# A change to a kernel

A Trainium2 kernel in Tile. Each change is traced through the code before it is run; then its result is given, and at the end why.

## The inputs

From the reference program:

~~~python
D_MODEL = 1024
BATCH = 1
SEQ = 1024
DEPTH = 1
N_MEM = 256
RWKV_HEAD = 64
RWKV_WIDTH = D_MODEL
RWKV_HEADS = RWKV_WIDTH // RWKV_HEAD
DECAY_LORA = 64
AAA_LORA = 64
VRES_LORA = 32
RWKV_GN_EPS = 64e-5
CONV_WIDTH = D_MODEL
CONV_KERNEL = 31
LN_EPS = 1e-5
MEM_HEADS = 4
MEM_WIDTH = D_MODEL
MEM_HEAD_DIM = MEM_WIDTH // MEM_HEADS
N_BRANCH = 3
RMS_EPS = 1e-6
SHIFT_SIZES = (RWKV_WIDTH, RWKV_WIDTH, RWKV_WIDTH, DECAY_LORA, AAA_LORA)
REST_SIZES = (RWKV_WIDTH, 2 * CONV_WIDTH, CONV_WIDTH, MEM_WIDTH, MEM_WIDTH, N_BRANCH * D_MODEL)
RWKV_SHIFT = sum(SHIFT_SIZES)
N_IN = RWKV_SHIFT + sum(REST_SIZES)
_first_inputs = first_inputs
_narrow_inputs = first_inputs
DEPTH_2 = 2
GLA_HEADS = 4
GLA_DK = 32
GLA_DV = 64
GLA_RANK = 16
GLA_GATE_TEMP = 16.0
DIFF_HEADS = 4
DIFF_HD = 64
DIFF_DV = 2 * DIFF_HD
HGRN_HEADS = 4
HGRN_DK = 64
HGRN_DV = 64
CHUNK = 16
Q_BLOCK = 128
ROPE_THETA = 10000.0
EPS = 1e-6
F_FLOOR = 1e-30
GLA_W = GLA_HEADS * GLA_DV
IN_W = sum(IN_SIZES)
def setup_inputs(seed=0):
    out = dict(first_inputs(seed))
    for name, value in second_inputs(seed + 1).items():
        if name != "x":
            out[name + "_2"] = value
    return out
def setup_inputs(seed=0):
    import zlib
    import numpy as np
    out = dict(_drawn_inputs(seed))
    spreads = {}
    factors = {'norm_pre_2': 2.986,
     'norm_post_2': 6.221,
     'gla_wa2_fwd_2': 7.369,
     'gla_ba_fwd_2': 8.0,
     'gla_wa2_bwd_2': 7.09,
     'gla_ba_bwd_2': 8.0,
     'gla_norm_2': 8.0,
     'diff_lq1_2': 8.0,
     'diff_lk1_2': 8.0,
     'diff_lq2_2': 6.663,
     'diff_lk2_2': 8.0,
     'diff_norm_2': 8.0,
     'hgrn_lb_logits_2': 7.618,
     'hgrn_norm_2': 8.0}
    for name, (base, spread) in spreads.items():
        noise = np.random.default_rng([zlib.crc32(name.encode()), seed]).standard_normal(out[name].shape)
        drawn = base * np.exp(spread * noise) if base else spread * noise
        out[name] = __import__('jax').numpy.asarray(drawn.astype(out[name].dtype))
    for name, factor in factors.items():
        out[name] = (out[name] * factor).astype(out[name].dtype)
    return out
~~~

## The kernel

This version passes the check below. Parts that the changes do not touch are left out, as marked.

~~~python
import math
from collections import deque
from contextlib import ExitStack, nullcontext
import numpy as np
import concourse.bass as bass
import concourse.tile as tile
from concourse import mybir
F32 = mybir.dt.float32
R32 = mybir.dt.float32r
BF16 = mybir.dt.bfloat16
U8 = mybir.dt.uint8
AF = mybir.ActivationFunctionType
ALU = mybir.AluOpType
# ... lines 14 to 28 stand in the diff
         ("b_proj_conv", 8), ("g_mem_norm", 8), ("g_final", 8), ("norm_pre_2", 16), ("norm_post_2", 16)]
VOFF, _o = {}, 0
for _n, _w in _VECS:
    VOFF[_n] = _o
# ... lines 33 to 38 left out
def _consts():
    C = {}
    p = np.arange(128)
# ... lines 42 to 55 left out
    C["rst"] = np.tile((t != 0) * 1.0, (128, 8))
    for h in (1, 2, 4, 8, 16, 32):
        C[f"blk{h}"] = ((s[:, None] // (2 * h) == t[None, :] // (2 * h)) & (s[:, None] // h != t[None, :] // h)) * 1.0
    C["eps"] = np.tile(np.array([1e-6, 64e-5, 1e-5, 8 * math.log(2.0), 0, 0, 0, 0]), (128, 1))
# ... lines 60 to 66 left out
NCONST = _o
def _rope():
# ... lines 69 to 71 left out
    p = np.arange(128) % 64
    fr = p % 16 + 16 * (p // 32)
    sg = np.where(p % 32 < 16, -1.0, 1.0)
    return np.ascontiguousarray(np.stack([np.cos(ang)[fr], sg[:, None] * np.sin(ang)[fr]], 1).astype(np.float32))
def pack(inp):
    f = np.ascontiguousarray
    A = {}
    A["consts"] = f(np.concatenate([a for a in _C.values()], axis=1).astype(np.float32))
    A["xT"] = f(inp["x"][0].T.reshape(8, 128, 1024).transpose(1, 0, 2))
    A["memT"] = f(inp["mem"][0].T.reshape(8, 128, 256).transpose(1, 0, 2))
    def ctiles(w):
        n = w.shape[1] // 128
        return f(w.reshape(8, 128, n, 128).transpose(2, 1, 0, 3))
# ... lines 85 to 91 stand in the diff
    cols.append(inp["w_dw"][0].reshape(31, 8, 128).transpose(2, 1, 0).reshape(128, 248))
    gh = (np.array([0, 2, 1, 3])[:, None] * 32 + np.arange(32)[None, :]).reshape(-1)
    cols.append(inp["gla_ba_fwd_2"][:, gh].T)
    cols.append(inp["gla_ba_bwd_2"][:, gh].T)
    cols.append(np.concatenate([inp["gla_norm_2"]] * 2, axis=1).T)
    cols.append(inp["diff_norm_2"].T)
    cols.append(np.concatenate([inp["hgrn_norm_2"]] * 2, axis=1).T)
    cols.append(inp["hgrn_lb_logits_2"].reshape(4, 128).T)
    cols.append(np.concatenate([inp["diff_lq1_2"], inp["diff_lq2_2"]], axis=1).T)
    cols.append(np.concatenate([inp["diff_lk1_2"], inp["diff_lk2_2"]], axis=1).T)
    A["vecs"] = f(np.concatenate(cols, axis=1))
    w2 = inp["w_in_2"]
    rp = np.concatenate([np.arange(0, 16), np.arange(32, 48), np.arange(16, 32), np.arange(48, 64)])
# ... lines 105 to 120 left out
class Stream:
    def __init__(self, tc, items):
        self.tc, self.q, self.g = tc, deque(items), None
    def burst(self, n=1):
        while n and (self.g or self.q):
            if self.g is None:
                self.g = self.q.popleft()()
            if self.g is None or next(self.g, True):
                self.g = None
            else:
                n -= 1
    def feed(self, n, late=0):
        with self.tc.high_priority(offset=-late):
            while n > 0 and (self.g or self.q):
                if self.g is None:
                    self.g = self.q.popleft()()
                for _ in self.g or ():
                    pass
                self.g = None
                n -= 1
    def reach(self, left):
        while len(self.q) > left or (len(self.q) == left and self.g):
            self.burst()
# ... lines 144 to 150 stand in the diff
    def C(self, n):
        o, w = COFF[n]
        return self.const[:, o:o + w]
    def V(self, n, j=0):
        o = VOFF[n] + j
        return self.vecs[:, o:o + 1]
    def act(self, out, in_, func=AF.Copy, **kw):
        with self.tc.issue_after(self.one_table) if self.one_table and func in (AF.Ln, AF.Exp) else nullcontext():
            self.nc.scalar.activation(out=out, in_=in_, func=func, **kw)
    def tt(self, out, a, b, op, eng=None):
        (eng or self.nc.vector).tensor_tensor(out=out, in0=a, in1=b, op=op)
    def mul(self, out, a, b, eng=None):
        self.tt(out, a, b, ALU.mult, eng)
    def stt(self, out, a, s, b, op0, op1):
        self.nc.vector.scalar_tensor_tensor(out=out, in0=a, scalar=s, in1=b, op0=op0, op1=op1)
    def ts(self, out, a, s1, s2, op0=ALU.mult, op1=ALU.add, eng=None):
        (eng or self.nc.vector).tensor_scalar(out=out, in0=a, scalar1=s1, scalar2=s2, op0=op0, op1=op1)
    def lo(self, out, src, hi, eng=None):
        self.tt(out, src, hi.bitcast(F32), ALU.subtract, eng)
    def put(self, o, sl, src, eng=None):
        self.act(o[0][:, sl], src)
        self.lo(o[1][:, sl], src, o[0][:, sl], eng)
    def wtile(self, src, ks=range(8), keep=None):
# ... lines 174 to 185 left out
    def mm3(self, ps, w, act, sl, ks=range(8), ends=None):
        first, last = (0, 7) if ends is None else ends
        for k in ks:
            (hi, lo), (ah, al) = w[k], act[k]
            for i, (l, r) in enumerate(((hi, ah), (hi, al), (lo, ah))):
                self.mm(ps, l, r[:, sl], k == first and i == 0, k == last and i == 2)
# ... lines 192 to 194 left out
    def mm(self, out, lhsT, rhs, start=True, stop=True):
        self.pin(self.nc.tensor.matmul(out, lhsT=lhsT, rhs=rhs, start=start, stop=stop))
    def tr(self, out, in_):
        self.pin(self.nc.tensor.transpose(out, in_, self.C("ident")))
    def mm2(self, out, lhsT, rhs, start=True, stop=True):
        for h in HEADS:
            self.mm(out[h], lhsT[h], rhs[h], start, stop)
    def build(self, upto=("rwkv", "comb", "layer0", "out0", "layer1", "out1")):
        nc, tc = self.nc, self.tc
        with ExitStack() as es:
            self.cp = es.enter_context(self.tpool(name="cp", bufs=1))
            self.wp = es.enter_context(self.tpool(name="wp", bufs=3))
            self.dr = es.enter_context(self.tpool(name="dr", bufs=1, space=DRAM))
            self.const = self.cp.tile([128, NCONST], F32, name="const")
            nc.sync.dma_start(out=self.const, in_=self.A["consts"])
            self.vecs = self.cp.tile([128, NVEC], F32, name="vecs")
            nc.sync.dma_start(out=self.vecs, in_=self.A["vecs"])
            for n in ("d_rwkv", "d_x", "d_y"):
                setattr(self, n, self.dr.tile([8, 128, 1024], F32, name=n))
            self.stg = es.enter_context(self.tpool(name="st", bufs=3))
            self.omu = self.derived("mu_shift", 0, 25, -1.0, 1.0)
            self.hw0 = self.derived("w0", 0, 16, 0.5, 0.0)
# ... lines 217 to 224 stand in the diff
                if "rwkv" in upto:
                    self.rwkv()
                if "comb" in upto:
                    self.combine()
# ... lines 229 to 233 left out
    def start(self, main):
        nc = self.nc
        with (self.tpool(name="nx", bufs=1) as p, self.tpool(name="nxp", bufs=1, space=PSUM) as pp,
              self.tpool(name="nxm", bufs=1, side="right") as pr, self.tpool(name="nxq", bufs=2, space=PSUM) as pm):
# ... lines 238 to 241 left out
            for k in range(8):
# ... lines 243 to 245 left out
                sq = p.tile([128, 1024], F32, tag="sq", bufs=2, name="sq")
                self.act(sq, x, AF.Square)
                for h, sl in self.halves():
                    self.mm(ss[h], self.C("ones"), sq[:, sl], k == 0, k == 7)
            rs = p.tile([128, 1024], F32, name="rs")
            for h, sl in self.halves():
                self.act(rs[:, sl], ss[h], AF.Ln, bias=self.eps(0), scale=1.0 / 1024)
            self.act(rs, rs, AF.Exp, scale=-0.5)
            self.one_table = None
            for h, sl in self.halves():
                for k in range(8):
                    t = xs[k][:, sl]
                    self.stt(t, t, self.V("g_norm", k), rs[:, sl], ALU.mult, ALU.mult)
# ... lines 259 to 268 stand in the diff
        return t
    def eps(self, i):
        o, _ = COFF["eps"]
        return self.const[:, o + i:o + i + 1]
    def spill(self, name):
# ... lines 274 to 287 stand in the diff
                self.nc.sync.dma_start(out=dst[:, sl], in_=t)
            yield
    def staged(self):
        return self.stg.tile([128, 512], F32, tag="st", name="st")
    def p_shift(self, j, dst=None, out=None):
        mu, om = self.V("mu_shift", j), self.omu[:, j:j + 1]
        last = self.stg.tile([128, 1], F32, tag="last", name="last", bufs=2)
        def evac(h, sl, ps):
            t = self.staged() if out is None else out[:, sl]
            self.act(t, ps, scale=om)
            self.stt(t[:, 1:512], ps[:, 0:511], mu, t[:, 1:512], ALU.mult, ALU.add)
# ... lines 299 to 304 left out
    def p_silu(self, w, dst):
        def evac(h, sl, ps):
            t = self.staged()
            self.act(t, ps, AF.Tanh, scale=0.5)
            self.stt(t, t, 1.0, ps, ALU.add, ALU.mult)
            return t
        return self.project(w, evac, dst)
    def p_silu_le(self, w, dst, halves=(0, 1)):
        def evac(h, sl, ps):
# ... lines 314 to 316 left out
            self.act(t, t, AF.Ln, bias=self.C("ones")[:, 0:1])
            self.stt(t, ps, 0.0, t, ALU.min, ALU.subtract)
            self.act(t, t, AF.Exp)
# ... lines 320 to 331 stand in the diff
        def evac(h, sl, ps):
            x, sw = self.staged(), self.staged()
            self.act(x, ps, scale=scale)
            self.nc.vector.stream_shuffle(out=sw, in_=x, mask=[(i + 16) % 32 for i in range(32)])
            self.mul(sw, sw, self.rot[1][:, sl], eng=self.nc.gpsimd)
            self.mul(x, x, self.rot[0][:, sl], eng=self.nc.gpsimd)
            self.tt(x, x, sw, ALU.add)
            return x
        return self.project(w, evac, dst)
    def p_glu(self, i, dst):
        ts = []
        def gate(h, sl, ps):
            t = self.staged()
            self.act(t, ps, AF.Tanh, scale=0.5, bias=self.hbg[:, i:i + 1])
            self.ts(t, t, 0.5, 0.5)
            ts.append(t)
        def evac(h, sl, ps):
            self.stt(ts[h], ps, self.V("b_glu", i), ts[h], ALU.add, ALU.mult)
# ... lines 350 to 429 stand in the diff
        src = self.D[f"u{i}"]
        if h == 0:
            nc.gpsimd.memset(u[:, 0:30], 0.0)
            nc.sync.dma_start(out=u[:, 30:542], in_=src[:, 0:512])
            self.spill(f"uc{i}")
        else:
            nc.sync.dma_start(out=u, in_=src[:, 482:1024])
        acc = p1.tile([128, 512], F32, tag="uacc", name="uacc")
        self.act(acc, u[:, 0:512], AF.Identity, scale=self.V("w_dw", 31 * i), bias=self.V("b_dw", i))
        acg = p1.tile([128, 512], F32, tag="uacg", name="acg")
        for j in range(31 - GT, 31):
            t = acg if j == 31 - GT else p1.tile([128, 512], F32, tag="ut", name="ut")
            self.ts(t, u[:, j:j + 512], self.V("w_dw", 31 * i + j), None, ALU.mult, ALU.bypass, eng=nc.gpsimd)
            if t is not acg:
# ... lines 444 to 449 stand in the diff
        yield lambda: self.p_shift(24, self.spill("lora"))
        for pr in range(8):
# ... lines 452 to 481 stand in the diff
        c = f32("c")
        nc.vector.tensor_tensor_scan(out=c, data0=self.C("rst"), data1=sg, initial=0.0, op0=ALU.mult, op1=ALU.add)
        E1 = p1.tile([128, 8, 65], F32, tag="E1", name="E1")
        ecm = p2.tile([128, 8], F32, tag="ecm", name="ecm")
        c3 = ch(c)
# ... lines 487 to 492 stand in the diff
        ei = d
        self.act(ei, d, AF.Exp, scale=KAP)
# ... lines 495 to 580 stand in the diff
                self.mm2(xps[:, 256 + i * 64:256 + i * 64 + 64], bk[:, 1, i], Vst[:, n])
                self.mm2(yvp[:, i * 64:i * 64 + 64], Vst[:, n], MM[:, i, 1])
# ... lines 583 to 596 stand in the diff
        nc.vector.tensor_copy(out=T16, in_=self.C("i16").rearrange("p (o c) -> p o c", o=1).to_broadcast([128, 8, 16]))
        for s in range(15):
            w = 15 - s
            B = p2.tile([128, 8, 16], F32, tag="B", name="B")
            nc.vector.stream_shuffle(out=B[:, :, 0:w], in_=N16[:, :, s + 1:16], mask=[s] * 16 + [16 + s] * 16)
# ... lines 602 to 640 stand in the diff
            S = S1
        for n in range(8):
            q, i = divmod(n, 4)
            AR, X, gKV = U["AR"][q][:, i], U["X"][q][:, i], U["KV"][q][:, i]
            if n % 2 == 0:
                c2 = self.chp.tile([128, 2, 256], F32, tag="ch", name="ch")
# ... lines 647 to 672 stand in the diff
    def unit_post(self, U):
        pr, sl, bv, ys = U["pr"], U["sl"], U["bv"], U["ys"]
        f32 = lambda tag, pool: pool.tile([128, 512], F32, tag=tag, name=tag)
        sq = f32("xc", self.rp)
# ... lines 677 to 682 stand in the diff
        self.act(ys, ys, AF.Identity, scale=self.V("gn_g", pr), bias=self.V("gn_b", pr))
        self.tt(bv, bv, ys, ALU.add)
        g = f32("xc", self.rp)
        self.nc.sync.dma_start(out=g, in_=self.D[f"g{pr}"][:, sl])
        self.stt(bv, bv, 0.5, g, ALU.mult, ALU.mult)
        if pr == 7:
            self.put(self.hT[pr], sl, bv)
        else:
            self.nc.sync.dma_start(out=self.d_rwkv[pr, :, sl], in_=bv)
    def halves(self):
        return [(h, slice(h * 512, h * 512 + 512)) for h in range(2)]
    def split_in(self, src, o, sl):
# ... lines 695 to 706 left out
        for h, sl in self.halves():
# ... lines 708 to 731 left out
        for _ in self.branch_tile(*args):
            pass
    def combine(self):
        nc, tc = self.nc, self.tc
        with ExitStack() as es:
            ob = es.enter_context(self.tpool(name="ob", bufs=1, side="right"))
            self.fl = es.enter_context(self.tpool(name="bfl", bufs=2, space=PSUM))
            OB = [(ob.tile([128, 1024], R32, name=f"oh{j}"), ob.tile([128, 1024], R32, name=f"ol{j}")) for j in range(8)]
            with self.tpool(name="b2", bufs=2) as p2:
# ... lines 741 to 746 left out
                fill = Stream(tc, [lambda j=j: self.branch_tile(p2, 1, j, OB, self.A["w_proj_conv"], None) for j in range(8)])
# ... lines 748 to 757 left out
    def mem_norm(self, pr, p, pp):
# ... lines 759 to 763 left out
        sq = p.tile([128, 8, 256], F32, name="msq")
# ... lines 765 to 769 left out
        self.act(rs, rs, AF.Exp, scale=-0.5)
# ... lines 771 to 775 left out
    def mem_kv(self, i, mT, pp):
        j, v = divmod(i, 2)
        hd, e = divmod(j, 2)
        for n, shape in (f"mk{j}", [128, 256]), (f"mv{hd}", [128, 2, 256]):
            if n not in self.D:
                self.D[n] = self.dr.tile(shape, F32, name=n)
        w = self.wtile(self.A["w_mem_kv"][8 * v + j])
        ps = pp.tile([128, 512], F32, tag="mp", name="ps")
# ... lines 784 to 788 left out
        if v:
            tp = pp.tile([128, 512], F32, tag="mt", name="tp")
# ... lines 791 to 799 left out
    def mem(self, pool, O, burst, start):
        nc = self.nc
        p1, p2 = pool("m1", 1), pool("m2", 2)
        mmp, scp, ptp = pool("mmm", 2, space=PSUM), pool("msc", 2, space=PSUM), pool("mpt", 2, space=PSUM)
# ... lines 804 to 846 left out
        def split(pt):
            PT = []
# ... lines 849 to 854 left out
        def values(hd, sl, vm, PT):
            for e in range(2):
                t = self.staged()
                nc.sync.dma_start(out=t, in_=self.D[f"mg{2 * hd + e}"][:, sl])
                ap = mmp.tile([128, 512], F32, tag="mm", name="ap")
                es_ = slice(e * 128, e * 128 + 128)
                n = 0
                for m in range(2):
                    for l, r in ((0, 0), (0, 1), (1, 0)):
                        self.mm(ap, vm[:, l, m, es_], PT[m][r], n == 0, n == 5)
                        n += 1
                self.stt(t, ap, 0.5, t, ALU.mult, ALU.mult)
                self.put(O[2 * hd + e], sl, t)
        turns, outs = deque(), deque()
        self.pinned = True
        for i in range(32 + 3):
            if i < 32:
                hd, h, tt = i // 8, i // 4 % 2, i % 4
# ... lines 873 to 890 left out
        self.pinned = False
    def conv_ln(self, cl, sp):
# ... lines 893 to 895 left out
        for h, sl in self.halves():
            U, acc = [], f32("acc")
# ... lines 898 to 908 left out
            for j in range(8):
                self.tt(U[j], U[j], mean, ALU.subtract)
                sq = acc if j == 0 else f32("sq", bufs=2)
# ... lines 912 to 930 left out
    def boundary(self, p2, sp, wout, Y, T, l, wk=None):
# ... lines 932 to 937 left out
        for t0, t1 in ((0, 512), (512, 1024)) if l != 1 else CUT:
# ... lines 939 to 941 left out
            for j in range(8):
# ... lines 943 to 960 left out
                for i in range(2 if l is None else 1):
                    sq = acc[i] if j == 0 else tile_("sq")
# ... lines 963 to 965 left out
            def rstd(a, name, scale=None):
# ... lines 967 to 969 left out
                src = st
                if scale is not None:
                    self.mul(r, st, scale)
                    self.mul(r, r, scale)
                    src = r
# ... lines 975 to 984 left out
            else:
                a = tile_("acc1", bufs=1) if l == 0 else None
                for j in range(8):
# ... lines 988 to 993 left out
                    if l == 0:
                        sq = a if j == 0 else tile_("sq")
# ... lines 996 to 1013 left out
    def layer_stream(self, l):
        W = self.A["w_in_2"][l]
        P = lambda j, n, **kw: lambda **hs: self.p_func(W[j], self.spill(f"{n}_{l}"), **kw, **hs)
        S = lambda j, n: lambda **hs: self.p_silu_le(W[j], self.spill(f"{n}_{l}"), **hs)
# ... lines 1018 to 1027 left out
        for hd in range(4):
            for n, j, sc in (("q", DQ, 0.125), ("k", DK, 1.0)):
                yield lambda j=j + hd, n=f"d{hd}{n}_{l}", sc=sc: self.p_rope(W[j], self.spill(n), sc)
            yield P(DV + hd, f"d{hd}v")
    def load(self, pool, name, sl=slice(0, 1024), tag=None):
        t = pool.tile([128, sl.stop - sl.start], F32, tag=tag or name, name="ld")
        self.nc.sync.dma_start(out=t, in_=self.D[name][:, sl])
        return t
# ... lines 1036 to 1056 left out
        self.act(r, st, AF.Ln, scale=inv, bias=self.eps(0))
        self.act(r, r, AF.Exp, scale=-0.5)
# ... lines 1059 to 1065 left out
        self.one_table = ld.ins
# ... lines 1067 to 1088 left out
        for h, sl in self.halves():
            x = self.diff_load(f"{hd}v", l, sl)
            tp = psum.tile([128, 512], F32, tag=tag, name="tp")
# ... lines 1092 to 1146 left out
                D = p2.tile([128, 4, 8], F32, tag="D", name="D")
# ... lines 1148 to 1182 left out
    def p_ga(self, l, halves=(0, 1)):
# ... lines 1184 to 1188 left out
        r3 = raw[:, 0:256].rearrange("p (k c) -> p k c", k=8)
# ... lines 1190 to 1193 left out
        dst = [self.spill(f"s0z{d}_{l}") for d in range(2)]
# ... lines 1195 to 1226 left out
            def burst():
                if next(count) % SKIP:
                    stream.burst()
# ... lines 1230 to 1262 left out
        rows = [self.dr.tile([128, 512], F32, name=f"sv{n}_{l}") for n in range(8)]
        self.D[f"sv_{l}"] = rows
        def tile(n):
            ts_ = slice(n * 128, n * 128 + 128)
            ps = self.fl.tile([128, 512], F32, tag="fl", name="ps")
            for k in range(8):
                (hi, lo), (ah, al) = w[k], self.hT[k]
                for i, (a, b) in enumerate(((ah, hi), (al, hi), (ah, lo))):
                    self.mm(ps, a[:, ts_], b, k == 0 and i == 0, k == 7 and i == 2)
                if k == 3:
                    yield
            t = self.staged()
            self.act(t, ps)
            nc.sync.dma_start(out=rows[n], in_=t)
            yield
# ... lines 1278 to 1281 left out
        self.act(e, e, AF.Exp, scale=-1.0)
        self.act(e, e, AF.Ln, bias=self.C("ones")[:, 0:1])
        return e
    def scan_prep(self, i, l, lb):
# ... lines 1286 to 1292 left out
        I = dict(i=i, G=G, cells=[(slice(64 * e + g * dk, 64 * e + g * dk + dk), e, g) for g in range(G) for e in range(2)])
# ... lines 1294 to 1311 left out
        I.update(q=ld("q", 4), k=k, g=g)
# ... lines 1313 to 1335 left out
    def scan_levels(self, I, burst):
        nc = self.nc
        p1, p2 = self.s1, self.s2
        G, cells, q, (kf, kb), (gf, gb) = I["G"], I["cells"], I["q"], I["k"], I["g"]
        T = lambda tag, pool: pool.tile([128, 1024], F32, tag=tag, name=tag)
        AT = [T(f"AT{g}", p1) for g in range(G)]
# ... lines 1342 to 1386 left out
        I.update(AT=AT, tots=tots)
    def scan_out(self, I, l, nw, burst):
        nc = self.nc
        p1, p2 = self.s1, self.s2
# ... lines 1391 to 1463 left out
    arrays, aps = {}, {}
    for name, a in packed.items():
        arrays[f"in_{name}_dram"] = a
        aps[name] = nc.dram_tensor(f"in_{name}_dram", a.shape, mybir.dt.from_np(a.dtype), kind="ExternalInput").ap()
# ... lines 1468 to 1473 left out
~~~

## The check

Each version is built for the chip and then run in the instruction-level simulator with its race detector on. The run must end, and the outputs must be finite and agree with the reference within bounds. A version can fail by a data race, a semaphore race, a deadlock, NaN or inf, wrong values, a read of memory that it has not written, or a refusal by the build. The simulator fills memory that was never written with NaN and refuses most reads of bytes that still belong to an earlier tile. Tile gives a tile its slot at its first write; tiles of one tag take their slots in the order in which the code first writes them, while other ready work may be reordered; a deadlock over slots is found when the kernel is built. The race detector takes semaphore waits and drains, with what follows from them, as order. Queue order serves between TensorE's matmuls and transposes, except in the row-tile case below; on another engine it does not order a compute instruction's write after an earlier compute instruction's read, whatever the distance. It also counts as data races, when nothing orders them, two engines on one PSUM bank and 32-partition quadrant, reads included; two matmuls from different row tiles of one tiling mode into one bank and quadrant; and two Pool instructions in which different Q7 cores both read or both write the same 16 partitions, the cores being counted from each operand's start partition. A wait on an engine's compute instruction covers its earlier compute instructions. Most reads of SBUF or PSUM bytes last written under another tensor's name are refused, padding included.

## Change 1, to the kernel above

~~~diff
--- before.py
+++ after.py
@@ -14,15 +14,17 @@
 AX = mybir.AxisListType
 PSUM = bass.MemoryType.PSUM
 DRAM = bass.MemoryType.DRAM
-LATE = 100
 PREP = 200
-KV, MB, TAIL, U0, HB = 4, 2, 5, 13, 1
+KV, MB = 4, 2
+STEPS, LEAD = 24, 9
 FIRST, SKIP, PV = 6, 14, 5
 RL, CUT = 2, ((0, 512), (512, 768), (768, 1024))
 GT = 11
 NEED = 10
 LAST = (0, 1, 6, 7, 2, 3, 4, 5)
 HEADS = (slice(0, 64), slice(64, 128))
+GRAM = (1, 0, 0, 1, 1, 1, 1, 1, 1, 1, 1, 1, 1, 1, 1, 1, 1, 0, 1, 0, 1, 0, 1, 0)
+PREP_AT = (9, 11, 13, 15, 17, 19)
 KAP = math.exp(-0.5)
 _VECS = [("g_norm", 8), ("mu_shift", 25), ("w0", 8), ("a0", 8), ("k_k", 8), ("k_a", 8), ("r_k", 8),
          ("gn_g", 8), ("gn_b", 8), ("b_glu", 16), ("b_dw", 8), ("ln_g", 8), ("ln_b", 8),
@@ -85,7 +87,10 @@
     A["w_in"] = ctiles(inp["w_in"][0])
     for n in ("w_proj_rwkv", "w_proj_conv", "w_proj_mem", "w_out", "w_mem_kv"):
         A[n] = ctiles(inp[n][0])
-    A["w_up"] = f(np.concatenate([inp["w_decay_up"][0], inp["w_aaa_up"][0]], axis=0))
+    up = np.zeros((128, 8, 2, 128), np.float32)
+    up[0:64, :, 0] = inp["w_decay_up"][0].reshape(64, 8, 128)
+    up[64:128, :, 1] = inp["w_aaa_up"][0].reshape(64, 8, 128)
+    A["w_up"] = f(up.reshape(128, 2048))
     cols = []
     for n, w in _VECS:
         cols.append(inp[n].reshape(w, 128).T)
@@ -144,7 +149,7 @@
 class Kern:
     def __init__(self, tc, A, out):
         self.tc, self.nc, self.A, self.out = tc, tc.nc, A, out
-        self.pinned, self.one_table, self.wlo_g = False, None, False
+        self.pinned, self.one_table, self.wlo_g, self.step = False, None, False, 4
         self.D = {}
     def tpool(self, **kw):
         return self.tc.tile_pool(reuse_waits="tile", **kw)
@@ -217,8 +222,6 @@
             self.oka = self.derived("k_a", 0, 8, -1.0, 1.0)
             self.hbg = self.derived("b_glu", 8, 8, 0.5, 0.0)
             self.hln = self.derived("ln_g", 0, 16, 0.5, 0.0)
-            self.z16 = self.cp.tile([1, 128], BF16, name="z16")
-            nc.vector.memset(self.z16, 0.0)
             with self.tpool(name="hp", bufs=1) as hp:
                 self.hT = [(hp.tile([128, 1024], R32, name=f"hh{k}"), hp.tile([128, 1024], R32, name=f"hl{k}"))
                            for k in range(8)]
@@ -259,10 +262,12 @@
                     self.put(self.hT[k], sl, t, nc.vector if h else nc.gpsimd)
             kv = Stream(self.tc, [lambda j=j: self.mem_kv(j, mT, pm) for j in range(16)])
             kv.feed(KV)
+            n = 0
             while kv.q:
                 main.feed(1)
                 kv.feed(2)
-            main.feed(17 - (17 - KV) // 2)
+                n += 1
+            main.feed(LEAD - n)
     def derived(self, name, j, n, a, b):
         t, o = self.cp.tile([128, n], F32, name="c_" + name), VOFF[name] + j
         self.ts(t, self.vecs[:, o:o + n], a, b)
@@ -274,14 +279,14 @@
         if name not in self.D:
             self.D[name] = self.dr.tile([128, 1024], F32, name=name)
         return self.D[name]
-    def project(self, wsrc, evac, dst=None, halves=(0, 1), step=4):
+    def project(self, wsrc, evac, dst=None, halves=(0, 1)):
         w = self.wtile(wsrc)
         for h in halves:
             sl = slice(h * 512, h * 512 + 512)
             ps = self.fl.tile([128, 512], F32, tag="fl", name="ps")
-            for k in range(0, 8, step):
-                self.mm3(ps, w, self.hT, sl, range(k, k + step))
-                if k + step < 8:
+            for k in range(0, 8, self.step):
+                self.mm3(ps, w, self.hT, sl, range(k, k + self.step))
+                if k + self.step < 8:
                     yield
             t = evac(h, sl, ps)
             if dst is not None:
@@ -320,12 +325,12 @@
             self.mul(t, t, ps)
             return t
         return self.project(w, evac, dst, halves)
-    def p_func(self, w, dst, func=AF.Copy, halves=(0, 1), step=4, **kw):
+    def p_func(self, w, dst, func=AF.Copy, halves=(0, 1), **kw):
         def evac(h, sl, ps):
             t = self.staged()
             self.act(t, ps, func, **kw)
             return t
-        return self.project(w, evac, dst, halves, step)
+        return self.project(w, evac, dst, halves)
     def p_rope(self, w, dst, scale):
         if self.rot is None:
             self.rot = self.rope(self.s1, ("Vst1", "AT1"))
@@ -350,80 +355,101 @@
             return ts[h]
         yield from self.project(self.A["w_in"][41 + i], gate)
         yield from self.project(self.A["w_in"][33 + i], evac, dst)
+        self.tap_q += [self.taps(i, h) for h in range(2)]
     def rwkv(self):
         nc, tc = self.nc, self.tc
         with ExitStack() as es, ExitStack() as es1:
             pool = lambda n, b, **kw: es.enter_context(self.tpool(name=n, bufs=b, **kw))
             self.fl = pool("fl", 2, space=PSUM)
-            main, fill = Stream(tc, self.rwkv_stream()), Stream(tc, self.rwkv_fillers())
-            FILL = len(fill.q)
-            self.start(main)
+            dense, bursts = self.rwkv_dense()
+            self.start(dense)
             p1 = self.r1 = es1.enter_context(self.tpool(name="r1", bufs=1, side="right"))
             p2, p3, p4 = self.r2, self.r3, self.r4 = pool("r2", 2), pool("r3", 3), pool("r4", 4)
             self.rp = pool("rp", 1)
             self.mmp, self.tp, self.gp, self.chp, self.yp = (
                 pool("mmp", 1, space=PSUM), pool("tp", 2, space=PSUM), pool("gp", 1, space=PSUM),
                 pool("chp", 1, space=PSUM), pool("yp", 1, space=PSUM))
-            self.L2 = [p1.tile([128, 4, 64], F32, name=f"l2{i}") for i in range(2)]
-            for t in self.L2:
-                nc.gpsimd.memset(t, 0.0)
-            self.wlo_g = True
-            units = [self.unit_prep(0)]
-            self.unit_gram(units[0])
-            units.append(self.unit_prep(1))
-            for u in range(16):
-                self.pinned = u >= U0
-                self.unit_chain(units[u], None if u % 2 == 0 else units[u - 1]["S"], (lambda: fill.burst(HB)) if u >= U0 else lambda: None)
-                self.pinned = False
-                if u == 14:
-                    self.unit_out(units[14])
-                    self.unit_gram(units[15])
-                    continue
-                if u < 15:
-                    self.unit_gram(units[u + 1])
-                if u < 14:
-                    units.append(self.unit_prep(u + 2))
-                self.unit_out(units[u])
-                if u < 14:
-                    self.unit_post(units[u])
-                    main.feed(2)
-                    fill.feed(len(fill.q) - TAIL - (FILL - TAIL) * (13 - u) // 14)
-            while len(fill.q) > 2 or fill.g:
-                fill.burst()
+            self.L2 = p1.tile([128, 8, 64], F32, name="l2")
+            nc.gpsimd.memset(self.L2, 0.0)
+            self.wlo_g, self.step = True, 2
+            self.pinned = True
+            units = [dict(pr=u // 2, sl=slice(u % 2 * 512, u % 2 * 512 + 512)) for u in range(16)]
+            self.tap_q, taken = deque(), 0
+            for _ in self.lead_in(units):
+                dense.burst(2)
+                taken += 2
+            left = bursts - taken
+            for u, U in enumerate(units):
+                chain = self.unit_chain(U, None if u % 2 == 0 else units[u - 1]["S"])
+                gram = self.unit_gram(units[u + 1]) if u < 15 else iter(())
+                prep = self.unit_prep(units[u + 2]) if u < 14 else iter(())
+                late = self.unit_prep_end(units[u + 1]) if 1 <= u < 15 else iter(())
+                post = self.unit_post(units[u - 1]) if 1 <= u < 15 else iter(())
+                for s in range(STEPS):
+                    next(chain, None)
+                    if GRAM[s]:
+                        for _ in range(GRAM[s]):
+                            next(gram, None)
+                    if s < 3:
+                        next(late, None)
+                    if s in (1, 3):
+                        next(post, None)
+                    if s in PREP_AT:
+                        next(prep, None)
+                    self.next_tap()
+                    done = left * (u * STEPS + s) // (16 * STEPS)
+                    dense.burst(left * (u * STEPS + s + 1) // (16 * STEPS) - done)
+                for g in (chain, gram, prep):
+                    for _ in g:
+                        pass
+                self.unit_out(U)
+            while self.tap_q:
+                self.next_tap()
+            self.pinned = False
+            while len(dense.q) > 2 or dense.g:
+                dense.burst()
             for h in range(2):
-                for f in fill.q:
+                for f in dense.q:
                     for _ in f(halves=(h,)):
                         pass
-                self.unit_post(units[14 + h])
+                for _ in self.unit_post(units[14 + h]):
+                    pass
                 sl = slice(h * 512, h * 512 + 512)
                 for j in range(7):
                     r = p2.tile([128, 512], F32, tag="krv"[j % 3], name="ri")
                     nc.sync.dma_start(out=r, in_=self.d_rwkv[j, :, sl])
                     self.put(self.hT[j], sl, r)
-            self.wlo_g = False
+            self.wlo_g, self.step = False, 4
             es1.close()
             with self.tpool(name="cl", bufs=1, side="right") as cl:
                 self.conv_ln(cl, self.tp)
+    def rwkv_dense(self):
+        q, n = [], 0
+        main, fill = list(self.rwkv_stream()), list(self.rwkv_fillers())
+        q += main[:LEAD]
+        main = main[LEAD:]
+        for u in range(16):
+            q += main[2 * u:2 * u + 2]
+            q += fill[len(fill) * u // 16:len(fill) * (u + 1) // 16]
+        q += main[32:]
+        return Stream(self.tc, q), 8 * (97 - LEAD - 2)
     def rwkv_fillers(self):
         for i in range(8):
             yield lambda i=i: self.p_glu(i, self.spill(f"u{i}"))
-            if i:
-                for h in range(2):
-                    yield lambda i=i, h=h: self.taps(i - 1, h)
             if i < 4:
                 for j in (2 * i, 2 * i + 1):
                     yield lambda j=j: self.p_func(self.A["w_in"][57 + j], self.spill(f"q{j}"), scale=1.0 / 16)
             else:
                 for j in (2 * i - 8, 2 * i - 7):
                     yield lambda j=j: self.p_silu(self.A["w_in"][65 + j], self.spill(f"mg{j}"))
-        for h in range(2):
-            yield lambda h=h: self.taps(7, h)
         for j in range(8):
             yield lambda j=j: self.p_silu(self.A["w_in"][49 + j], self.spill(f"cg{j}"))
         for b in range(3):
             for j in range(8):
-                yield lambda j=8 * b + j, **hs: self.p_func(self.A["w_in"][73 + j], self.spill(f"y{j}"), AF.Tanh, step=1,
-                                                            scale=0.5, **hs)
+                yield lambda j=8 * b + j, **hs: self.p_func(self.A["w_in"][73 + j], self.spill(f"y{j}"), AF.Tanh, scale=0.5, **hs)
+    def next_tap(self):
+        while self.tap_q and next(self.tap_q[0], True):
+            self.tap_q.popleft()
     def taps(self, i, h):
         nc, p1 = self.nc, self.r1
         u = p1.tile([128, 542], F32, tag="uh", name="uh")
@@ -444,6 +470,7 @@
                 self.tt(acg, acg, t, ALU.add, eng=nc.gpsimd)
         for j in range(1, 31 - GT):
             self.stt(acc, u[:, j:j + 512], self.V("w_dw", 31 * i + j), acc, ALU.mult, ALU.add)
+            yield False
         self.tt(acc, acc, acg, ALU.add)
         nc.sync.dma_start(out=self.D[f"uc{i}"][:, h * 512:h * 512 + 512], in_=acc)
     def rwkv_stream(self):
@@ -452,30 +479,41 @@
             for n, j in (("k", 8), ("r", 0), ("v", 16)):
                 yield lambda n=n, j=j, pr=pr: self.p_shift(j + pr, self.spill(f"{n}{pr}"))
             yield lambda pr=pr: self.p_silu(self.A["w_in"][25 + pr], self.spill(f"g{pr}"))
-    def unit_prep(self, u):
+    def lead_in(self, units):
+        yield from self.unit_prep(units[0])
+        yield from self.unit_prep_end(units[0])
+        prep = self.unit_prep(units[1])
+        for n, _ in enumerate(self.unit_gram(units[0])):
+            if n > 6:
+                next(prep, None)
+            yield
+        for _ in prep:
+            yield
+        yield from self.unit_prep_end(units[1])
+    def unit_prep(self, U):
         nc = self.nc
-        pr, hf = divmod(u, 2)
-        sl = slice(hf * 512, hf * 512 + 512)
+        pr, sl = U["pr"], U["sl"]
         p1, p2, p4, mmp, tp = self.r1, self.r2, self.r4, self.mmp, self.tp
         f32 = lambda tag, pool=p1: pool.tile([128, 512], F32, tag=tag, name=tag)
         ch = lambda t: t.rearrange("p (n c) -> p n c", c=64)
-        U = dict(pr=pr, sl=sl)
         def load(tag, src, pool=p2):
             t = f32(tag, pool)
             nc.sync.dma_start(out=t, in_=src[:, sl])
             return t
         k, r, v = (load(n, self.D[f"{n}{pr}"]) for n in ("k", "r", "v"))
-        lx = load("lx", self.D["lora"], p1)
+        lx = load("sq", self.D["lora"], p1)
         self.act(lx[0:64], lx[0:64], AF.Tanh)
-        wup = p2.tile([128, 128], F32, tag="wup", name="wup")
-        nc.sync.dma_start(out=wup, in_=self.A["w_up"][:, pr * 128:pr * 128 + 128])
+        wup = p2.tile([128, 256], F32, tag="wup", name="wup")
+        nc.sync.dma_start(out=wup, in_=self.A["w_up"][:, pr * 256:pr * 256 + 256])
         zps = mmp.tile([128, 512], F32, tag="mm", name="zps")
-        self.mm(zps, wup[0:64], lx[0:64])
+        self.mm(zps, wup[:, 0:128], lx)
+        yield
         sg = f32("sg")
         self.act(sg, zps, AF.Tanh, bias=self.hw0[:, pr:pr + 1], scale=0.5)
         self.ts(sg, sg, 0.5, 0.5)
         aps = mmp.tile([128, 512], F32, tag="mm", name="aps")
-        self.mm(aps, wup[64:128], lx[64:128])
+        self.mm(aps, wup[:, 128:256], lx)
+        yield
         av = f32("av")
         self.act(av, aps, AF.Tanh, bias=self.hw0[:, 8 + pr:9 + pr], scale=0.5)
         self.ts(av, av, 0.5, 0.5)
@@ -487,6 +525,7 @@
         cm = c3[:, :, 31:32]
         d = sg
         self.tt(ch(d), c3, cm.to_broadcast([128, 8, 64]), ALU.subtract)
+        yield
         self.act(E1[:, :, 1:65], ch(d), AF.Exp, scale=-KAP)
         self.act(E1[:, :, 0:1], cm, AF.Exp, scale=KAP)
         self.act(ecm.rearrange("p (n o) -> p n o", o=1), cm, AF.Exp, scale=-KAP)
@@ -495,86 +534,98 @@
         gN = p2.tile([128, 8], F32, tag="gN", name="gN")
         self.mul(gN[:, 0:7], E1[:, 0:7, 64], ecm[:, 1:8])
         nc.vector.tensor_copy(out=gN[:, 7:8], in_=E1[:, 7, 64:65])
+        yield
         sq = f32("sq")
         self.act(sq, k, AF.Square, scale=self.V("k_k", pr))
         nps = mmp.tile([128, 512], F32, tag="mm", name="nps")
         self.mm(nps, self.C("bones"), sq)
+        yield
         ri = sq
         self.ts(ri, nps, 1e-24, None, op0=ALU.max, op1=ALU.bypass)
         self.act(ri, ri, AF.Ln, scale=2.0 ** 16)
         self.act(ri, ri, AF.Exp, scale=-0.5, bias=self.eps(3))
         kkn = f32("kkn")
         self.stt(kkn, k, self.V("k_k", pr), ri, ALU.mult, ALU.mult)
+        U.update(k=k, r=r, v=v, E1=E1, kkn=kkn, av=av, c=c, gN=gN, ecm=ecm, ei=ei)
+        yield
+    def unit_prep_end(self, U):
+        pr, k, r, v, E1, kkn, av = (U[n] for n in ("pr", "k", "r", "v", "E1", "kkn", "av"))
+        ch = lambda t: t.rearrange("p (n c) -> p n c", c=64)
         ARs = []
         for q in range(2):
             qs = slice(4 * q, 4 * q + 4)
-            AR = p4.tile([128, 4, 128], F32, tag="AR", name="AR")
+            AR = self.r4.tile([128, 4, 128], F32, tag="AR", name="AR")
             self.stt(AR[:, :, 0:64], ch(kkn)[:, qs], -1.0, E1[:, qs, 0:64], ALU.mult, ALU.mult)
             self.mul(AR[:, :, 64:128], ch(r)[:, qs], E1[:, qs, 1:65])
             ARs.append(AR)
+        U.update(AR=ARs)
         bt = kkn
         self.mul(bt, kkn, av)
         kp = av
         self.act(kp, av, AF.Identity, scale=self.V("k_a", pr), bias=self.oka[:, pr:pr + 1])
         self.mul(kp, kp, k)
-        pb = c
+        U.update(bt=bt, kp=kp)
+        yield
+        pb = U["c"]
         self.stt(pb, r, self.V("r_k", pr), kp, ALU.mult, ALU.mult)
-        bps = mmp.tile([128, 512], F32, tag="mm", name="bps")
+        bps = self.mmp.tile([128, 512], F32, tag="mm", name="bps")
         self.mm(bps, self.C("bones"), pb)
-        bv = f32("bv", self.r3)
+        yield
+        bv = self.r3.tile([128, 512], F32, tag="bv", name="bv")
         self.mul(bv, bps, v)
-        U.update(AR=ARs, gN=gN, ecm=ecm, bv=bv, ei=ei, bt=bt, kp=kp, v=v)
-        return U
+        U.update(bv=bv)
+        yield
     def unit_gram(self, U):
         nc = self.nc
         p1, p2, p4, tp = self.r1, self.r2, self.r4, self.tp
-        ARs, gN, ei, bt, kp, v = (U[n] for n in ("AR", "gN", "ei", "bt", "kp", "v"))
+        v = U["v"]
         f32 = lambda tag, pool=p1: pool.tile([128, 512], F32, tag=tag, name=tag)
         ch = lambda t: t.rearrange("p (n c) -> p n c", c=64)
         q4 = lambda tag, pool, w=64: pool.tile([128, 4, w], F32, tag=tag, name=tag)
-        ident = self.C("ident")
+        psum = lambda: tp.tile([128, 512], F32, tag="t", name="tps")
         NM = p1.tile([128, 8, 2, 64], F32, tag="NM", name="NM")
         mask = lambda n: self.C(n).rearrange("p (o u c) -> p o u c", o=1, u=1).to_broadcast([128, 2, 2, 64])
         YV = f32("YV", p2)
-        for n in ("X", "KV", "bT", "M", "TT"):
+        for n in ("X", "KV", "bT", "M"):
             U[n] = []
-        vps = tp.tile([128, 512], F32, tag="t", name="vps")
+        vps = psum()
         for n in range(8):
             for h in HEADS:
                 self.mm(vps[h, n * 64:n * 64 + 64], v[h, n * 64:n * 64 + 64], self.C("bctr")[h, h])
         Vst = p1.tile([128, 8, 64], F32, tag="Vst", name="Vst")
         self.act(Vst.rearrange("p n c -> p (n c)"), vps)
-        for q in range(2):
-            qs = slice(4 * q, 4 * q + 4)
-            AR = ARs[q]
-            BK = p2.tile([128, 2, 4, 64], F32, tag="BK", name="BK")
-            for x, src in enumerate((bt, kp)):
-                self.mul(BK[:, x], ch(src)[:, qs], ch(ei)[:, qs])
-            MM = p4.tile([128, 4, 2, 64], F32, tag="M", name="MM")
-            for i in range(0, 4, 2):
-                n = 4 * q + i
-                g = self.gp.tile([128, 2, 4, 64], F32, tag="g", name="g")
-                for e in range(2):
-                    for x in range(2):
-                        self.mm2(g[:, e, 2 * x:2 * x + 2], BK[:, x, i + e], AR[:, i + e])
-                self.mul(NM[:, n:n + 2], g[:, :, 0::2], mask("strict"))
-                self.mul(MM[:, i:i + 2], g[:, :, 1::2], mask("incl"))
+        yield
+        BKs, MMs, bks = [], [], []
+        def grams(q, i):
+            AR, n = U["AR"][q], 4 * q + i
+            if i == 0:
+                BK = p2.tile([128, 2, 4, 64], F32, tag="BK", name="BK")
+                for x, src in enumerate((U["bt"], U["kp"])):
+                    self.mul(BK[:, x], ch(src)[:, 4 * q:4 * q + 4], ch(U["ei"])[:, 4 * q:4 * q + 4])
+                BKs.append(BK)
+                MMs.append(p4.tile([128, 4, 2, 64], F32, tag="M", name="MM"))
+            BK, MM = BKs[q], MMs[q]
+            g = self.gp.tile([128, 2, 4, 64], F32, tag="g", name="g")
+            for e in range(2):
+                for x in range(2):
+                    self.mm2(g[:, e, 2 * x:2 * x + 2], BK[:, x, i + e], AR[:, i + e])
+            self.mul(NM[:, n:n + 2], g[:, :, 0::2], mask("strict"))
+            self.mul(MM[:, i:i + 2], g[:, :, 1::2], mask("incl"))
+        def turned(q):
             bk = p4.tile([128, 2, 4, 64], F32, tag="bT", name="bk")
-            tps = tp.tile([128, 512], F32, tag="t", name="tps")
+            tps = psum()
             for x in range(2):
                 for i in range(2):
                     c0 = x * 256 + i * 128
-                    self.tr(tps[:, c0:c0 + 128], BK[:, x, 2 * i:2 * i + 2].rearrange("p n c -> p (n c)"))
+                    self.tr(tps[:, c0:c0 + 128], BKs[q][:, x, 2 * i:2 * i + 2].rearrange("p n c -> p (n c)"))
             t5 = tps.rearrange("p (x n h c) -> p x n h c", x=2, n=2, h=2)
             for i, rows in enumerate(HEADS):
                 for e, h in enumerate(HEADS):
-                    o, src = bk[h, :, i::2], t5[rows, :, :, e]
-                    if i == e or True:
-                        self.act(o, src)
-                    else:
-                        nc.vector.tensor_copy(out=o, in_=src)
-            xps = tp.tile([128, 512], F32, tag="t", name="xps")
-            yvp = tp.tile([128, 512], F32, tag="t", name="yvp")
+                    self.act(bk[h, :, i::2], t5[rows, :, :, e])
+            bks.append(bk)
+        def values(q):
+            bk, MM = bks[q], MMs[q]
+            xps, yvp = psum(), psum()
             for i in range(4):
                 n = 4 * q + i
                 self.mm2(xps[:, i * 64:i * 64 + 64], NM[:, n, 1], Vst[:, n])
@@ -583,14 +634,29 @@
             X, gKV = q4("X", p4), q4("gKV", p4)
             x4 = xps.rearrange("p (x n c) -> p x n c", x=2, c=64)
             self.act(X, x4[:, 0])
-            self.mul(gKV, x4[:, 1], gN[:, qs].rearrange("p (n o) -> p n o", o=1).to_broadcast([128, 4, 64]))
+            self.mul(gKV, x4[:, 1], U["gN"][:, 4 * q:4 * q + 4].rearrange("p (n o) -> p n o", o=1).to_broadcast([128, 4, 64]))
             self.act(YV[:, q * 256:q * 256 + 256], yvp[:, 0:256])
             for n, t in (("X", X), ("KV", gKV), ("bT", bk[:, 0]), ("M", MM[:, :, 0])):
                 U[n].append(t)
+        grams(0, 0)
+        yield
+        grams(0, 2)
+        yield
+        turned(0)
+        yield
+        grams(1, 0)
+        yield
+        values(0)
+        grams(1, 2)
+        yield
+        turned(1)
+        yield
+        values(1)
+        yield
         Nst = NM[:, :, 0]
         n16 = f32("n16")
-        m16 = self.C("m16").rearrange("p (o c) -> p o c", o=1).to_broadcast([128, 8, 64])
-        self.mul(ch(n16), Nst, m16)
+        wide = lambda n: self.C(n).rearrange("p (o c) -> p o c", o=1).to_broadcast([128, 8, 64])
+        self.mul(ch(n16), Nst, wide("m16"))
         N16 = p1.tile([128, 8, 16], F32, tag="N16", name="N16")
         nc.vector.tensor_reduce(out=N16, in_=n16.rearrange("p (n b t) -> p n t b", b=4, t=16), axis=AX.X, op=ALU.add)
         T16 = p1.tile([128, 8, 16], F32, tag="T16", name="T16")
@@ -602,39 +668,40 @@
             tm = p1.tile([128, 8, 16], F32, tag="tm", name="tm")
             self.mul(tm[:, :, 0:w], B[:, :, 0:w], T16[:, :, s:s + 1].to_broadcast([128, 8, w]))
             self.tt(T16[:, :, s + 1:16], T16[:, :, s + 1:16], tm[:, :, 0:w], ALU.add)
+            if s % 3 == 2 and s < 14:
+                yield
         Tst = n16
         self.mul(Tst.rearrange("p (n b t) -> p n b t", b=4, t=16),
                  T16.rearrange("p n (o t) -> p n o t", o=1).to_broadcast([128, 8, 4, 16]),
                  self.C("m16").rearrange("p (o b t) -> p o b t", o=1, b=4).to_broadcast([128, 8, 4, 16]))
-        for q in range(2):
-            qs = slice(4 * q, 4 * q + 4)
-            T4 = ch(Tst)[:, qs]
-            L1, L2 = q4("L1", p2), self.L2[q]
-            nl = q4("nl", p1)
-            self.mul(nl, Nst[:, qs], self.C("ml1").rearrange("p (o c) -> p o c", o=1).to_broadcast([128, 4, 64]))
-            nc.vector.transpose(out=L1, in_=nl)
-            for b in (0, 64):
-                nc.vector.transpose(out=L2[b + 32:b + 64, :, 0:32], in_=Nst[b:b + 32, qs, 32:64])
-            y = q4("yst", p1)
-            for lv in range(2):
-                Tb = q4("Tb", p2)
-                nc.vector.transpose(out=Tb, in_=T4)
-                yp_ = tp.tile([128, 512], F32, tag="t", name="yps1")
-                for i in range(4):
-                    self.mm2(yp_[:, i * 64:i * 64 + 64], (L1, L2)[lv][:, i], T4[:, i])
-                self.act(y.rearrange("p n c -> p (n c)"), yp_[:, 0:256])
-                for i in range(4):
-                    self.mm2(yp_[:, 256 + i * 64:256 + i * 64 + 64], Tb[:, i], y[:, i])
-                d4 = yp_[:, 256:512].rearrange("p (n c) -> p n c", c=64)
-                TT = q4("TT", p4) if lv else T4
-                self.tt(TT, T4, d4, ALU.add)
-            U["TT"].append(TT)
-        U["YV"] = YV
-    def unit_chain(self, U, S, burst):
+        yield
+        T8 = ch(Tst)
+        t8 = lambda tag, pool=p1: pool.tile([128, 8, 64], F32, tag=tag, name=tag)
+        L1, nl = t8("L1"), t8("yst")
+        self.mul(nl, Nst, wide("ml1"))
+        nc.vector.transpose(out=L1, in_=nl)
+        for b in (0, 64):
+            nc.vector.transpose(out=self.L2[b + 32:b + 64, :, 0:32], in_=Nst[b:b + 32, :, 32:64])
+        for lv in range(2):
+            Tb = t8("Tb")
+            nc.vector.transpose(out=Tb, in_=T8)
+            yps = psum()
+            for n in range(8):
+                self.mm2(yps[:, n * 64:n * 64 + 64], (L1, self.L2)[lv][:, n], T8[:, n])
+            y = t8("yst")
+            self.act(y.rearrange("p n c -> p (n c)"), yps)
+            yield
+            dps = psum()
+            for n in range(8):
+                self.mm2(dps[:, n * 64:n * 64 + 64], Tb[:, n], y[:, n])
+            TT = t8("TT", p2) if lv else T8
+            self.tt(TT, T8, ch(dps), ALU.add)
+            yield
+        U["TT"], U["YV"] = TT, YV
+    def unit_chain(self, U, S):
         p2, p3 = self.r2, self.r3
         gN = U["gN"]
-        yps = self.yp.tile([128, 512], F32, tag="y", name="yps")
-        self.mm(yps, self.z16, self.const[0:1, 0:256].bitcast(BF16), True, False)
+        yps = U["y"] = self.yp.tile([128, 512], F32, tag="y", name="yps")
         if S is not None:
             S1 = p3.tile([128, 64], F32, tag="S", name="S1")
             self.act(S1, S, scale=U["ecm"][:, 0:1])
@@ -647,26 +714,25 @@
             c1 = c2[:, n % 2]
             ysl = yps[:, n * 64:n * 64 + 64]
             Z = X
-            if S is not None:
+            first = S is None
+            if not first:
                 self.mm2(c1[:, 0:64], AR[:, 0:64], S)
                 Z = p2.tile([128, 64], F32, tag="Z", name="Z")
                 self.tt(Z, c1[:, 0:64], X, ALU.add)
                 gS = p2.tile([128, 64], F32, tag="gS", name="gS")
                 self.stt(gS, S, gN[:, n:n + 1], gKV, ALU.mult, ALU.add)
-                burst()
-            self.mm2(c1[:, 64:128], U["TT"][q][:, i], Z)
+                self.mm2(ysl, S, AR[:, 64:128], True, False)
+                yield
+            self.mm2(c1[:, 64:128], U["TT"][:, n], Z)
             SA = p2.tile([128, 64], F32, tag="SA", name="SA")
             self.act(SA, c1[:, 64:128])
-            burst()
+            yield
             self.mm2(c1[:, 128:192], U["bT"][q][:, i], SA)
             Sn = p3.tile([128, 64], F32, tag="S", name="S")
-            self.stt(Sn, c1[:, 128:192], gN[:, n:n + 1], gKV if S is None else gS, ALU.mult, ALU.add)
-            if S is not None:
-                self.mm2(ysl, S, AR[:, 64:128], False, False)
-            self.mm2(ysl, SA, U["M"][q][:, i], False, n == 7)
-            burst()
-            S = Sn
-        U["S"], U["y"] = S, yps
+            self.stt(Sn, c1[:, 128:192], gN[:, n:n + 1], gKV if first else gS, ALU.mult, ALU.add)
+            self.mm2(ysl, SA, U["M"][q][:, i], first, True)
+            S = U["S"] = Sn
+            yield
     def unit_out(self, U):
         U["ys"] = self.rp.tile([128, 512], F32, tag="ys", name="ys", bufs=2)
         self.tt(U["ys"], U["y"], U["YV"], ALU.add)
@@ -677,6 +743,7 @@
         self.act(sq, ys, AF.Square)
         vps = self.mmp.tile([128, 512], F32, tag="mm", name="vps2")
         self.mm(vps, self.C("bones"), sq)
+        yield
         self.act(sq, vps, AF.Ln, scale=1.0 / 64, bias=self.eps(1))
         self.act(sq, sq, AF.Exp, scale=-0.5)
         self.mul(ys, ys, sq)
~~~

### Trace

1. The diff in order.
   - Constants: `LATE`, `TAIL`, `U0`, `HB` go. `STEPS, LEAD = 24, 9`, `GRAM` and `PREP_AT` come in.
   - `pack`: `w_up` becomes [128, 2048], zero-padded.
   - `z16` goes.
   - `start`: 9 items are fed ahead instead of 17.
   - `project` takes its step from `self.step`. `p_glu` queues taps in `tap_q`.
   - `rwkv`: a step loop interleaves chain(u), gram(u+1), prep(u+2), prep_end(u+1), post(u-1), taps and one `dense` stream (PSUM tags fl, mm, t, g, ch, y).
   - `rwkv_dense` merges the two streams, and `taps` becomes a generator.
   - `unit_prep` is split: `lx` takes tag sq, and wup is [128, 256].
   - `unit_gram` is cut into segments. L2, L1, yst, Tb and TT are 8 chunks wide.
   - `unit_chain`: new start flags on `ysl`. `unit_post` yields once.

2. `w_up`. `up[0:64, :, 0]` holds decay and `up[64:128, :, 1]` holds aaa, so columns `pr*256` to `pr*256+255` are [decay | aaa]. `mm(zps, wup[:, 0:128], lx)` contracts 128 rows. Rows 64-127 multiply finite lora values by zero, and `aps` is the mirror case. Both use full rows, so no row-tile pair meets in bank mm. The values are unchanged.

3. `ysl` without the zero matmul. Each n issues `mm2(ysl, S, AR, True, False)` and then `mm2(ysl, SA, M, first, True)`. The PSUM page of the Trainium skill says that a `first_mm` clears the bits of the whole bank × quadrant but not the data. Group n closes before group n+1 opens, no other tile is in that bank, and the matmuls go through `pin`. Finished columns keep their data. For n = 0 of an even unit, `first` is True and the single matmul overwrites. Correct.

4. Segment counts. The gram generator yields 1 (Vst) + 7 (grams, turned, values) + 4 (s = 2, 5, 8, 11) + 1 (Tst) + 4 = 17, so call 18 sets TT. `GRAM` sums to 1 + 14 + 3 = 18. unit_prep yields 6 times and `PREP_AT` has 6 entries. prep_end yields 3 times and is called at s = 0, 1, 2. The chain yields 24 or 23 times against STEPS = 24. In addition chain, gram and prep are drained. Every key (`AR` set at s = 0, read at s = 3) is set before use.

5. Slots with one buffer. `ei` (tag sg) of u+1 is last read in `grams(1, 0)` at s = 6, and sg of u+2 is written at s = 11. kkn and av of u+1 are also last read at s = 6 and are rewritten at 19 and 13. c is read at s = 1 and rewritten at 13. `lx` on tag sq ends with aps at s = 11, before `sq` at s = 17. These close.

6. Could tag mm (bufs 1) deadlock? At s = 1, late writes `bps`, then post writes `vps2`, while `self.mul(bv, bps, v)` comes at s = 2. vps2 waits for that vector multiply, and pinned matmuls queue behind vps2. The multiply needs only bps, v and a `bv` slot. bv has 3 slots, and bv(u-2) was finished by post in the previous iteration. It is ready work and may move ahead of the chain's vector ops, so no cycle forms.

7. `gN` has 2 slots. gN(u+2) is written at s = 15 while chain(u) reads gN(u) until n = 7. Its readers (`values` of u+2 and chain(u+2)) come in later iterations, so the write can be delayed past the chain. No matmul before that needs it. Delay only. AR, M, bT, X and gKV have 4 slots for two units of 2, TT and YV have 2 for two units, and ys and bv suffice for 14 and 15.

8. Moved DRAM reads: `load(n, self.D[f"{n}{pr}"])` in prep(u+2) starts at s = 9 of iteration u. Is k, r, v of that pr already spilled in code order? Only the `dense` position decides it. With `self.step` = 2 each half yields after k = 0, 2, 4 and again after the spill DMA, so a projection costs 8 bursts and the half-0 DMA is issued in its 4th. An exhausted generator costs nothing. This agrees with `8 * (97 - LEAD - 2)` = 688, as 33 main + 56 fillers + 8 extra glu halves of the work = 97.

9. Bursts taken. lead_in yields 6 (prep 0) + 3 + 17 (gram 0, with all 6 prep-1 segments taken at n = 7 to 12) + 0 + 3 = 29. At 2 bursts each, `taken` = 58 and `left` = 630. Before s = 9 of iteration u the bursts issued are 58 + 630·(24u + 9)//384, because `next(prep, None)` stands before `dense.burst` in the step.

10. Queue positions. After the 9 lead items (lora and pr 0, 1), group 2m holds k, r of pr = m+2 and group 2m+1 starts with v. Fillers before group g number 56g//16. The first 24 filler items are 32 projections, the rest one each.
    - pr 2 (u = 2): v2 follows 6 projections, so 52 bursts are needed; 58 + 93 = 151 issued.
    - pr 4 (u = 6): group 5 follows 10 main + 17 items (23) = 33, so 268 are needed; 58 + 251 = 309 issued.
    - pr 5 (u = 8): 14 + 32 = 46, so 372 needed; 387 issued.
    - pr 6 (u = 10): 18 + 39 = 57, so 460 needed; 58 + 408 = 466 issued.
    - pr 7 (u = 12): group 11 follows 22 main + 38 items (46) = 68, so 548 needed; 630·297//384 = 487, and 58 + 487 = 545 issued.

11. The margin for pr 7 is negative by 3. At s = 9 of iteration 12, 544 bursts finished 68 projections. Burst 545 popped the v7 item, so `self.spill("v7")` has made `D["v7"]` and no KeyError stops the trace, and the generator stands at its first yield. Only the k = 0, 1 matmuls of half 0 are traced. prep(units[14]) has `sl` = 0:512 and now issues `nc.sync.dma_start(out=t, in_=src[:, sl])` from v7. The write `dma_start(out=dst[:, sl], in_=t)` comes with burst 548, later in the code.

12. Could dependency tracking turn this round? Dependencies follow code order, so the later spill becomes a write after this read, not its producer. `self.dr.tile([128, 1024], F32, name="v7")` has no earlier writer. k7 and r7 (group 10) are complete. The read therefore finds bytes never written. They would reach Vst and `bv` of unit 14.

13. Remaining places. `taps` yields False, so `next_tap` takes one multiply-add per call; u{i} is spilled before its taps are queued, and leftovers are drained. The tail with `dense.q` runs every y item either way. L2 keeps its zeroed blocks, since the transposes write only `[b+32:b+64, :, 0:32]`. SBUF shrinks slightly: lx −2 KiB, z16 −256 B, wup +1 KiB.

14. Weighing. The tag-mm and gN overlaps only cost time. The load of v7 ahead of its spill is fixed by code order and arithmetic, so it occurs on every schedule. The forecast is a read of never-written memory, in the v load of unit 14.

Verdict before the run: it reads memory that it has not written, or goes out of bounds (chance of passing: 8 in 100).

### Result

The version produced NaN or inf.

~~~text
NonfiniteError: v7_14440 has 65536 nan elements, 100%
~~~

## Trying a fix

Step 11 found it. The 65536 nan elements of v7_14440 are 128 × 512, the half tile that prep(units[14]) loads at step 9 of iteration 12. By then 545 bursts are issued, while the half-0 spill needs 548. Queueing one more main item ahead supplies the order without altering the burst budget.

~~~diff
--- before.py
+++ after.py
@@ -427,6 +427,6 @@
         q, n = [], 0
         main, fill = list(self.rwkv_stream()), list(self.rwkv_fillers())
-        q += main[:LEAD]
-        main = main[LEAD:]
+        q += main[:LEAD + 1]
+        main = main[LEAD + 1:]
         for u in range(16):
             q += main[2 * u:2 * u + 2]
~~~

The v7 item now follows 22 main items and 43 filler projections, so its half-0 spill needs 524 bursts against 545 issued. Pairs 4, 5 and 6 need 236, 340 and 436 against 309, 387 and 466. The item total, the 688 bursts and the nine items fed in start stay. The risks are a slot or scheduling shift and a fault in the last units or the tail that the NaN hid; both look smaller than the repair's margin. Chance of passing: 82 in 100.

The patched version passed the check.

The pass confirms that, in the simulator, v7's first half is now spilled before its load; it was not run on a chip. The counts recount exactly, but lean on `p_shift`'s left-out closing lines. The patch cures the fault by moving production earlier, and undoes nothing of the change. From `v2` on, each k and v item moves ahead of the three or four fillers that stood directly before it; the r and g items keep their places. Pair 7 keeps the smallest margin, 21 bursts, so a new quota would need recounting.

## Why change 1 failed

Tile's dependencies follow the traced accesses, so a spill traced after a load is no producer for it. The order in which the code issues the two decides, and here a burst quota sets that order.

Before the change, `start` fed 17 main items, and `main.feed(2)` ran whole items after each unit. All 33 were spilled after unit 7, well before the prep of unit 14 in iteration 12. The merged queue puts fillers, among them glu items that cost double, ahead of the last pairs, and `burst` can stop inside an item.

A chip would be harmed too (not run): the code itself loads v7 before the spill, so unit 14 would use whatever bytes lie there.

The trace in hindsight. The forecast was right: it named the unwritten v7 half, which the run reports as NaN. Step 11 decides it, on the counts of steps 8 to 10, which recount exactly. Step 8's count of 8 bursts for a shifted projection leans on `p_shift`, whose closing lines are left out; the message bears it out. The result settles step 12's question, whether the later spill could order the load. The patched version keeps the designs of steps 3, 6 and 7, so those doubts are answered for the check only.

To carry over. When producers are drawn from a merged queue by a burst quota, count for each consumer the bursts issued before its load against the queue position of its spill, weighting items by their real cost. Do it up to the last pair, since in this case earlier pairs had margin and only the last did not.
